# A change to a kernel

A Trainium2 kernel in raw Bass for eight cores. Each change is traced through the code before it is run; then its result is given, and at the end why.

## The inputs

From the reference program:

~~~python
D_MODEL = 1024
BATCH = 8
SEQ = 4096
DEPTH = 1
N_HEADS = 8
HEAD_DIM = 64
D_ATTN = N_HEADS * HEAD_DIM
BLOCK = 256
TOPK = 3
Q_CHUNK = 32
NUM_BUCKETS = 32
MAX_DISTANCE = 128
D_RNN = D_MODEL
RNN_BLOCKS = 16
RNN_BLOCK_DIM = D_RNN // RNN_BLOCKS
CONV_WIDTH = 4
LRU_C = 8.0
D_FF = 4 * D_MODEL
EPS = 1e-6
IN_SPLITS = (D_ATTN, D_ATTN, D_ATTN, D_RNN, D_RNN, D_MODEL, D_MODEL)
D_IN = sum(IN_SPLITS)
kernel_name = "hybrid_moba_rglru_gated_block"
def setup_inputs(seed: int = 0) -> dict:
    key = jax.random.key(seed)
    ks = jax.random.split(key, 20)
    L, D = DEPTH, D_MODEL
    nrm = lambda k, shape, s: jax.random.normal(k, shape, jnp.float32) * s
    u = jax.random.uniform(ks[13], (L, D_RNN), jnp.float32, minval=0.9, maxval=0.999)
    sa = u ** (1.0 / LRU_C)
    lam = jnp.log(sa) - jnp.log1p(-sa)
    return {
        "x": nrm(ks[0], (BATCH, SEQ, D), 1.0),
        "norm1_w": 1.0 + nrm(ks[1], (L, D), 0.02),
        "w_in": nrm(ks[2], (L, D, D_IN), D ** -0.5),
        "b_gate": nrm(ks[3], (L, 2, D), 0.1),
        "q_norm_w": 1.0 + nrm(ks[4], (L, HEAD_DIM), 0.02),
        "k_norm_w": 1.0 + nrm(ks[5], (L, HEAD_DIM), 0.02),
        "rel_bias": nrm(ks[6], (NUM_BUCKETS, N_HEADS), 0.2),
        "conv_w": nrm(ks[7], (L, CONV_WIDTH, D_RNN), CONV_WIDTH ** -0.5),
        "conv_b": nrm(ks[8], (L, D_RNN), 0.02),
        "w_rg_a": nrm(ks[9], (L, RNN_BLOCKS, RNN_BLOCK_DIM, RNN_BLOCK_DIM), RNN_BLOCK_DIM ** -0.5),
        "b_rg_a": nrm(ks[10], (L, D_RNN), 0.1),
        "w_rg_i": nrm(ks[11], (L, RNN_BLOCKS, RNN_BLOCK_DIM, RNN_BLOCK_DIM), RNN_BLOCK_DIM ** -0.5),
        "b_rg_i": nrm(ks[12], (L, D_RNN), 0.1),
        "lru_lambda": lam,
        "w_proj_attn": nrm(ks[14], (L, D_ATTN, D), D_ATTN ** -0.5),
        "w_proj_rnn": nrm(ks[15], (L, D_RNN, D), D_RNN ** -0.5),
        "w_out": nrm(ks[16], (L, D, D), D ** -0.5),
        "norm2_w": 1.0 + nrm(ks[17], (L, D), 0.02),
        "w_ff1": nrm(ks[18], (L, D, D_FF), D ** -0.5),
        "w_ff2": nrm(ks[19], (L, D_FF, D), D_FF ** -0.5),
    }
~~~

## The kernel

This version passes the check below. Parts that the changes do not touch are left out, as marked.

~~~python
import os
import math
import contextlib
import numpy as np
import ml_dtypes
import concourse.bass as bass
import concourse.mybir as mybir
from concourse.bass_utils import run_bass_kernel_spmd
F32 = mybir.dt.float32
BF16 = mybir.dt.bfloat16
AF = mybir.ActivationFunctionType
ALU = mybir.AluOpType
AX = mybir.AxisListType
S, D, NH, DH = 4096, 1024, 8, 64
DIN, DFF = 5632, 4096
NT, CH, NCH, TPC = 32, 512, 8, 4
NB = 16
EPS = 1e-6
NEG = -30000.0
NCORES = 8
class Prog:
    ENGS = ('sync', 'scalar', 'vector', 'gpsimd', 'tensor')
    LAT = 200.0
    def __init__(self):
        self.ops = []
        self.barriers = []
        self.nowaw = set()
        self.fam = []
        self.dbg = None
        self.alias = {}
        self.run = {}
        self.bind = {}
        self.pool = (5, 6, 7)
    def add(self, eng, fn, reads=(), writes=(), dsem=None, cost=100.0, nbytes=0, nowaw=False, fam=None):
        self.ops.append((eng, fn, tuple(reads), tuple(writes), dsem, float(cost), nbytes))
        self.fam.append(fam)
        if nowaw:
            self.nowaw.add(len(self.ops) - 1)
        return len(self.ops) - 1
    def barrier(self):
        self.barriers.append(len(self.ops))
# ... lines 42 to 79 left out
    def _schedule(self, deps, window):
# ... lines 81 to 83 left out
        order = {e: [] for e in self.ENGS}
# ... lines 85 to 89 left out
        LAT = self.LAT
# ... lines 91 to 216 left out
    def emit(self, nc, final_wait_keys=(), window=256):
# ... lines 218 to 220 left out
        order, seg_orders = self._schedule(deps, window)
# ... lines 222 to 239 left out
        def skip(j, i):
            return (ops[j][0] == 'tensor' and ops[i][0] == 'tensor'
                    and ops[j][4] is None and ops[i][4] is None)
# ... lines 243 to 272 left out
        for sname in sem_names:
            sems[sname] = stack.enter_context(nc.semaphore(sname.replace(':', '_')))
# ... lines 275 to 305 left out
                def _(e):
                    run_engine('sync', e)
                @block.scalar
                def _(e):
                    run_engine('scalar', e)
                @block.vector
                def _(e):
                    run_engine('vector', e)
                @block.gpsimd
                def _(e):
                    run_engine('gpsimd', e)
                @block.tensor
                def _(e):
                    run_engine('tensor', e)
class Late:
    def __init__(self, gid, fn):
        self.gid = gid
        self.fn = fn
        self.rep = fn(5)
        self.shape = self.rep.shape
        self.dtype = self.rep.dtype
    def __getitem__(self, k):
        return Late(self.gid, lambda b: self.fn(b)[k])
    def rearrange(self, pat, **kw):
        return Late(self.gid, lambda b: self.fn(b).rearrange(pat, **kw))
class Banks:
    def __init__(self, aps):
        self.aps = aps
    def __getitem__(self, i):
        return self.aps[i] if i < 1000 else Late(i, lambda b: self.aps[b])
class Arena:
    def __init__(self, t, nbytes):
        self.t = t
        self.cap = nbytes
        self.off = 0
    def mark(self):
        return self.off
    def reset(self, m):
        self.off = m
    def at(self, off, free_shape, dtype):
        keep, self.off = self.off, off
        v = self.alloc(free_shape, dtype)
        self.off = keep
        return v
    def alloc(self, free_shape, dtype):
        esz = 4 if dtype == F32 else 2
        nel = 1
        for s_ in free_shape:
            nel *= s_
        nbytes = nel * esz
        off = (self.off + 63) // 64 * 64
        assert off + nbytes <= self.cap, ("arena overflow", off, nbytes, self.cap)
        self.off = off + nbytes
        v = self.t[:, off // 2:(off + nbytes) // 2]
        if dtype == F32:
            v = v.bitcast(F32)
        if len(free_shape) == 2:
            v = v.rearrange("p (a b) -> p a b", a=free_shape[0], b=free_shape[1])
        elif len(free_shape) == 3:
            v = v.rearrange("p (a b c) -> p a b c", a=free_shape[0], b=free_shape[1], c=free_shape[2])
        return v
def _t5_bucket(n):
    n = np.maximum(n, 0)
    nf = np.maximum(n, 1).astype(np.float32)
    large = 16 + (np.log(nf / np.float32(16)) / np.float32(math.log(8.0)) * np.float32(16)).astype(np.int32)
    large = np.minimum(large, 31)
    return np.where(n < 16, n, large)
def _host_consts():
# ... lines 374 to 376 left out
    G = np.zeros((33, 384), np.float32)
# ... lines 378 to 386 left out
    E = np.zeros((NH, 16, S), np.float32)
# ... lines 388 to 401 left out
def build_nc(debug=False, phases=(1, 2, 3)):
    nc = bass.Bass("TRN2", target_bir_lowering=False)
    dt_in = lambda name, shape, dt=F32: nc.dram_tensor(name, list(shape), dt, kind="ExternalInput").ap()
# ... lines 405 to 415 left out
    wrga_d = dt_in("w_rg_a", [16, 64, 64])
    wrgi_d = dt_in("w_rg_i", [16, 64, 64])
    cid_d = dt_in("c_identb", [128, 128], BF16)
    cJ_d = dt_in("c_J", [128, 128], BF16)
    cG_d = dt_in("c_G", [33, 384])
    cE_d = dt_in("c_E", [NH, 16, S], BF16)
    cm_d = dt_in("c_mtab", [128, 512], BF16)
    out_d = nc.dram_tensor("out", [NCH, 8, 128, CH], F32, kind="ExternalOutput").ap()
    dram = lambda name, shape, dt=BF16: nc.dram_tensor(name, list(shape), dt, kind="Internal").ap()
    scr_w = dram("scr_w", [NH, 384])
    scr_k = dram("scr_k", [NH, 80, S])
# ... lines 427 to 437 left out
    P = Prog()
    ARENA_BYTES = 212480
    st = contextlib.ExitStack()
    with st:
        arena_t = st.enter_context(nc.sbuf_tensor("arena", [128, ARENA_BYTES // 2], BF16))
        AR = Arena(arena_t, ARENA_BYTES)
        psum_t = st.enter_context(nc.psum_tensor("bank", [128, 4096], F32))
        bankf = [psum_t[:, i * 512:(i + 1) * 512] for i in range(8)]
        bankb = Banks([b.bitcast(BF16) for b in bankf])
        bankf = Banks(bankf)
        def _fsize(ap):
            n_ = 1
            for d_ in ap.shape[1:]:
                n_ *= d_
            return n_
        def op(eng, meth, reads, writes, cost=None, **kw):
            if cost is None:
                if eng == 'tensor':
                    nmov = _fsize(kw['rhs']) if 'rhs' in kw else 128
                    cost = max(nmov, 128) / 2.4 + 6.0
                    if 'rhs' in kw and kw['rhs'].dtype == F32:
                        cost *= 5
                else:
                    ref_ap = kw.get('out', kw.get('ap', kw.get('in_')))
                    nel = _fsize(ref_ap)
                    if eng == 'scalar':
                        cost = nel * 0.8333 + (98.0 if ref_ap.dtype == BF16 else 170.0)
                        for o_ in ('scale', 'bias'):
                            if o_ in kw and not isinstance(kw[o_], float):
                                cost += 89.0
                    elif eng == 'vector':
                        f_ = 1.04
                        if meth in ('tensor_tensor', 'scalar_tensor_tensor', 'tensor_reduce'):
                            f_ = 1.08
                            if meth == 'tensor_reduce':
                                nel = _fsize(kw['in_'])
                        elif meth == 'tensor_tensor_scan':
                            f_ = 2.2
                        elif kw.get('in_', kw.get('in0', ref_ap)).dtype == BF16 and ref_ap.dtype == BF16:
                            f_ = 0.52
                        cost = nel * f_ + 145.0
                    else:
                        f_ = 2.3 if meth == 'tensor_tensor' else 1.0
                        cost = nel * f_ + 150.0
            fam = None
            if eng == 'scalar' and 'func' in kw:
                fam = {AF.Exp: 'exp', AF.Tanh: 'tanh', AF.Ln: 'ln', AF.Sqrt: 'sqrt'}.get(kw['func'])
            late = [k_ for k_ in kw if isinstance(kw[k_], Late)]
            def go(e):
                a_ = dict(kw)
                for k_ in late:
                    a_[k_] = kw[k_].fn(P.bind[kw[k_].gid])
                return getattr(e, meth)(**a_)
            return P.add(eng, go, reads, writes, cost=cost, fam=fam)
        def dma(q, out, in_, dsem, reads, writes, nowaw=False, run=2048, **kw):
            esz = 4 if in_.dtype == F32 else 2
            nb = esz * in_.shape[0] * _fsize(in_)
            i = P.add(q, lambda e, kw=kw: e.dma_start(out=out, in_=in_, **kw), reads, writes, dsem=dsem,
                      cost=(1200.0 if q == 'gpsimd' else 400.0), nbytes=nb, nowaw=nowaw)
            P.run[i] = run
            return i
        K = 1024
# ... lines 500 to 509 left out
        qkcol = AR.alloc([2], F32)
        qkw = AR.alloc([1], F32)
        ssqk = AR.alloc([2, 16], F32)
        kmsum = AR.alloc([4, 2], F32)
        kmT = AR.alloc([4, 32], BF16)
        gm = AR.alloc([NH, 16], F32)
        top8 = AR.alloc([NH, 8], F32)
        maskb = AR.alloc([NH, 16], BF16)
        wbda = AR.alloc([8, 128], BF16)
        wbdi = AR.alloc([8, 128], BF16)
        sq = AR.alloc([1024], F32)
        nsq = [sq[:, 0:512], sq[:, 512:1024]]
        nacc = [AR.alloc([CH], F32) for _ in range(2)]
        nrs = nacc[0]
        qk = [AR.alloc([512], BF16) for _ in range(2)]
        kst = AR.alloc([4, CH], BF16)
        qst = AR.alloc([4, CH], BF16)
        maskT = AR.alloc([CH], BF16)
        vst = AR.alloc([NH, TPC, 128], BF16)
        NPT = 4
        PT = [AR.alloc([1024], BF16) for _ in range(NPT)]
        NG = 6
        kg = [AR.alloc([1024], BF16) for _ in range(NG)]
        vg = [AR.alloc([1024], BF16) for _ in range(NG)]
        qb = [AR.alloc([CH], BF16) for _ in range(2)]
        oT = [AR.alloc([CH], BF16) for _ in range(2)]
        rden = AR.alloc([CH], F32)
        BT = AR.alloc([NH, 256], BF16)
        hT = AR.alloc([8, CH], BF16)
        r0 = (AR.off + 63) // 64 * 64
        AR.reset(r0)
        NR = 2
        xr, cv, cvb, rr, ii, aa, gq = [], [], [], [], [], [], []
        for _ in range(NR):
            xr.append(AR.alloc([CH + 3], F32))
            cv.append(AR.alloc([CH], F32))
            cvb.append(AR.alloc([CH], BF16))
            rr.append(AR.alloc([CH], F32))
# ... lines 548 to 551 left out
        oaT = AR.alloc([4, CH], BF16)
        t1 = AR.alloc([CH], F32)
        t2 = AR.alloc([CH], F32)
        mT = AR.alloc([8, CH], BF16)
        xres = nsq
        r1 = AR.off
        u0 = (AR.off + 63) // 64 * 64
        AR.reset(u0)
        uT = AR.alloc([32, CH], BF16)
        x1T = AR.at(u0, [8, CH], F32)
        xT = AR.at(u0 + 16 * K, [8, CH], F32)
        hX = AR.at(u0, [8, CH], BF16)
        NWS = 5
        ws = [AR.alloc([4096], BF16) for _ in range(NWS)]
        build_nc.sbuf = (AR.off, ARENA_BYTES)
        xk = lambda m: ['uT%d' % (16 + 2 * m), 'uT%d' % (17 + 2 * m)]
        x1k = lambda m: ['uT%d' % (2 * m), 'uT%d' % (2 * m + 1)]
        hTk = ['hT%d' % i for i in range(8)]
        mTk = ['mT%d' % i for i in range(8)]
        wfree = list(range(NWS))
        wused = {}
        def take(nm, img, n_):
            if nm in wused:
                return wused[nm]
            i = wfree.pop(0)
            wused[nm] = i
            dma('sync', ws[i][:, 0:n_], img, 'ld_ws%d' % i, ['im_' + nm], ['ws%d' % i])
            return i
        def done(nm):
            wfree.append(wused.pop(nm))
        AR.reset(r0)
        stg = [AR.alloc([4096], F32) for _ in range(3)]
        assert AR.off <= r1, (AR.off, r1)
        AR.reset(u0)
        tabx = AR.alloc([NH], F32)
        Gs = AR.alloc([384], F32)
        Js = AR.alloc([128], BF16)
        wrow = AR.alloc([384], BF16)
        hk = AR.alloc([8, 256], BF16)
        for i in range(16):
            P.alias['uT%d' % i] = ['tabx', 'Gs', 'Js', 'wrow', 'hk']
        stk = ['stg%d_%d' % (j, pc) for j in range(3) for pc in range(4)]
        for i in range(NR):
            for nm in ('xr', 'xrh', 'cv', 'cvb', 'rr', 'ii', 'aa', 'gq'):
                P.alias['%s%d' % (nm, i)] = stk
        for nm in ['ornT%d' % i for i in range(8)] + mTk + ['oaT', 't1', 't2']:
            P.alias[nm] = stk
        def xslot(c):
            return (x1T, x1k, 'y') if c == 1 else (xT, xk, 'x')
        def hslot(c):
            return {1: (mT, 'mT'), 2: (hX, 'uT')}.get(c, (hT, 'hT'))
        def load_xT(c, parts=1):
            xt, xkk, nm = xslot(c)
            for pc in range(parts):
                w_ = 8 // parts
                keys = [k_ for m in range(pc * w_, (pc + 1) * w_) for k_ in xkk(m)]
                dma('sync', xt[:, pc * w_:(pc + 1) * w_, :], xT_d[c][:, pc * w_:(pc + 1) * w_, :], nm + 'T%d' % pc, [], keys)
        def load_stage(j):
            for pc in range(4):
                dma('sync', stg[j][:, pc * 1024:(pc + 1) * 1024], wqkv_d[j][:, pc * 1024:(pc + 1) * 1024], 'stg%d_%d' % (j, pc), [], ['stg%d_%d' % (j, pc)])
        def conv_stage(j):
            i = wfree.pop(0)
            wused['qkv%d' % j] = i
            for pc in range(4):
                ce = ('scalar', 'vector')[pc % 2]
                op(ce, 'copy' if ce == 'scalar' else 'tensor_copy', ['stg%d_%d' % (j, pc)], ['ws%d' % i], out=ws[i][:, pc * 1024:(pc + 1) * 1024],
                   in_=stg[j][:, pc * 1024:(pc + 1) * 1024])
        def keep_stage(j):
            i = wused['qkv%d' % j]
            dma('sync', img_qkv[j], ws[i], 'iq%d' % j, ['ws%d' % i], ['im_qkv%d' % j])
        op('vector', 'memset', [], ['tabx'], ap=tabx[32:33, :], constant=NEG)
        op('vector', 'memset', [], ['onesf'], ap=onesf, constant=1.0)
        load_xT(0, 4)
        dma('gpsimd', nwc, nw_d, 'c0b', [], ['nwc'])
        dma('gpsimd', tabx[0:32, :], relb_d, 'c1a', ['tabx'], ['tabx'])
        dma('gpsimd', Gs[0:33, :], cG_d, 'c1b', [], ['Gs'])
        dma('gpsimd', Js, cJ_d, 'c1c', [], ['Js'])
        dma('sync', identb, cid_d, 'c0a', [], ['identb'])
        for j in range(3):
            load_stage(j)
        dma('gpsimd', qkcol, qk_d, 'c0e', [], ['qkcol'])
        dma('gpsimd', mtab, cm_d.rearrange("p (a b c) -> p a b c", a=2, b=16, c=16), 'c0d', [], ['mtab'])
        dma('gpsimd', scr_k[:, 64:80, :], cE_d, 'c4', [], ['kE'])
        dma('gpsimd', pvec, pvec_d.rearrange("p (t j) -> p t j", t=8, j=11), 'c0c', [], ['pvec'])
        op('tensor', 'matmul', ['tabx', 'Gs'], ['B7'], out=bankf[7][0:8, 0:384], lhsT=tabx[0:33, :], rhs=Gs[0:33, :], start=True, stop=True)
        op('vector', 'tensor_copy', ['B7'], ['wrow'], out=wrow[0:8, :], in_=bankf[7][0:8, 0:384])
        dma('gpsimd', scr_w, wrow[0:8, :], 'c2', ['wrow'], ['scr_w'])
        dma('gpsimd', hk, bass.AP(scr_w.tensor, 0, [[1, 128], [384, 8], [1, 256]]), 'c3', ['scr_w'], ['hk'])
        op('gpsimd', 'memset', [], ['vst'], ap=vst.rearrange("p a b c -> p (a b c)"), constant=1.0)
        op('vector', 'memset', [], ['kmT'], ap=kmT.rearrange("p a b -> p (a b)"), constant=0.0)
        op('vector', 'memset', [], ['halo'], ap=halo.rearrange("p a b -> p (a b)"), constant=0.0)
        op('vector', 'memset', [], ['hstate'], ap=hstate, constant=0.0)
        op('gpsimd', 'memset', [], ['wbda'], ap=wbda.rearrange("p a b -> p (a b)"), constant=0.0)
        op('gpsimd', 'memset', [], ['wbdi'], ap=wbdi.rearrange("p a b -> p (a b)"), constant=0.0)
        casts = []
        for src, img, nm, n_ in ((wrnn_d, img_rnn, 'rnn', 4), (wgat_d, img_gat, 'gat', 8), (wout_d, img_o, 'o', 2), (w1_d, img_1, 'w1_', 8), (w2_d, img_2, 'w2_', 8)):
            for i in range(n_):
                casts.append((nm + str(i), src[i][:, :, 0:512], img[i].rearrange("p (a b) -> p a b", b=512)))
        def cast_next(mark=None):
            if casts:
                nm, src, img = casts.pop(0)
                dma('gpsimd', img, src, 'im_' + nm, [mark] if mark else [], ['im_' + nm])
        gctr = [0]
        dctr = [999]
        gset = [(0, 1, 2, 3, 4, 5, 6)]
        pvset = [(4, 5)]
        def gb():
            gctr[0] += 1
            if gset[0] is None:
                dctr[0] += 1
                return dctr[0]
            return gset[0][gctr[0] % len(gset[0])]
        def norm_square(m, src, skeys):
            d_, dk = (nacc[m], 'nacc%d' % m) if m < 2 else (nsq[m % 2], 'nsq%d' % (m % 2))
            op('scalar', 'activation', skeys, [dk], out=d_, in_=src, func=AF.Square)
            if m >= 2:
                op('gpsimd' if m % 2 else 'vector', 'tensor_tensor', ['nacc%d' % (m % 2), dk], ['nacc%d' % (m % 2)], out=nacc[m % 2], in0=nacc[m % 2], in1=d_, op=ALU.add)
        def norm_stat():
            bk = gb()
            op('vector', 'tensor_tensor', ['nacc0', 'nacc1'], ['nacc0'], out=nacc[0], in0=nacc[0], in1=nacc[1], op=ALU.add)
            op('tensor', 'matmul', ['nacc0', 'onesf'], ['B%d' % bk], out=bankf[bk], lhsT=onesf, rhs=nacc[0], start=True, stop=True)
            op('scalar', 'activation', ['B%d' % bk], ['nacc0'], out=nrs, in_=bankf[bk], func=AF.Ln, scale=1.0 / D, bias=EPS)
            op('scalar', 'activation', ['nacc0'], ['nacc0'], out=nrs, in_=nrs, func=AF.Exp, scale=-0.5)
        def norm_apply(m, src, skeys, wcol, dst, dkey):
            op('vector', 'scalar_tensor_tensor', skeys + ['nacc0', 'nwc'], [dkey], out=dst, in0=src, scalar=nwc[:, wcol:wcol + 1], in1=nrs, op0=ALU.mult, op1=ALU.mult)
        def FE_norm(c, first=False):
            L = []
            if not first:
                L.append((0.1, lambda: load_xT(c)))
            for m in range(8):
                L.append((0.1, lambda m=m: norm_square(m, xslot(c)[0][:, m, :], xslot(c)[1](m))))
            L.append((2.5, norm_stat))
            return L
        def FE_apply(c):
            xt, xkk, _ = xslot(c)
            ht, hk_ = hslot(c)
            for m in range(8):
                norm_apply(m, xt[:, m, :], xkk(m), m, ht[:, m, :], hk_ + '%d' % m)
            if c:
                dma('sync', scr_h[c], ht.rearrange("p a b -> p (a b)"), 'sh' + hk_, [hk_ + '%d' % m for m in range(8)], ['scr_h%d' % c])
        fctr = [0]
        def fproj(c, tl, nm):
            ht, hk_ = hslot(c)
            bk = gb()
            w_ = wused[nm]
            for dt_ in range(8):
                op('tensor', 'matmul', [hk_ + '%d' % dt_, 'ws%d' % w_], ['B%d' % bk], out=bankf[bk], lhsT=ht[:, dt_, tl * 128:(tl + 1) * 128],
                   rhs=ws[w_][:, dt_ * 512:(dt_ + 1) * 512], start=(dt_ == 0), stop=(dt_ == 7))
            return bk
        def fnormT(bk):
            i = fctr[0] % 2
            fctr[0] += 1
            sk, qk_k, ss = 'nsq%d' % i, 'qk%d' % i, 'ss%d' % i
            op('scalar', 'activation', ['B%d' % bk], [sk], out=nsq[i], in_=bankf[bk], func=AF.Square)
            op('vector', 'tensor_reduce', [sk], [ss], out=ssqk[:, i, 0:8], in_=nsq[i].rearrange("p (a b) -> p a b", a=8, b=64), axis=AX.X, op=ALU.add)
            op('scalar', 'activation', [ss], [ss], out=ssqk[:, i, 8:16], in_=ssqk[:, i, 0:8], func=AF.Ln, scale=1.0 / DH, bias=EPS)
            op('scalar', 'activation', [ss], [ss], out=ssqk[:, i, 0:8], in_=ssqk[:, i, 8:16], func=AF.Exp, scale=-0.5)
            op('vector', 'tensor_tensor', ['B%d' % bk, ss], [qk_k], out=qk[i].rearrange("p (a b) -> p a b", a=8, b=64),
               in0=bankf[bk].rearrange("p (a b) -> p a b", a=8, b=64), in1=ssqk[:, i, 0:8].unsqueeze(2).to_broadcast([128, 8, 64]), op=ALU.mult)
            bt = gb()
            for pr in range(4):
                op('tensor', 'transpose', [qk_k, 'identb'], ['B%d' % bt], out=bankb[bt][:, pr * 128:(pr + 1) * 128], in_=qk[i][:, pr * 128:(pr + 1) * 128], identity=identb)
            return bt
        def FE_k(c, tl):
            bt = fnormT(fproj(c, tl, 'qkv1'))
            op('vector', 'tensor_scalar', ['B%d' % bt, 'qkw'], ['kst%d' % tl], out=kst[:, :, tl * 128:(tl + 1) * 128],
               in0=bankb[bt][:, 0:512].rearrange("p (a b) -> p a b", a=4, b=128), scalar1=qkw[:, 0:1], scalar2=None, op0=ALU.mult)
            if tl == 3:
                kk = ['kst%d' % i for i in range(4)]
                kd = scr_k.rearrange("(a two) p s -> two p a s", two=2)
                for two in range(2):
                    dma('sync', kd[two][0:64, :, c * CH:(c + 1) * CH], kst[two * 64:two * 64 + 64], 'sk%d' % two, kk, ['dk%d_%d' % (c, two)], run=1024)
                op('vector', 'tensor_reduce', kk, ['kmsum'], out=kmsum, in_=kst.rearrange("p a (b s) -> p a b s", b=2, s=256), axis=AX.X, op=ALU.add)
                for two in range(2):
                    op('vector', 'tensor_scalar', ['kmsum'], ['kmT%d_%d' % (c, two)], out=kmT[two * 64:two * 64 + 64, :, two * 16 + 2 * c:two * 16 + 2 * c + 2],
                       in0=kmsum[two * 64:two * 64 + 64], scalar1=1.0 / 256, scalar2=None, op0=ALU.mult)
        def FE_q(c, tl):
            b = 2 * c + tl // 2
            bt = fnormT(fproj(c, tl, 'qkv0'))
            sl = slice(tl * 128, (tl + 1) * 128)
            op('vector', 'tensor_copy', ['B%d' % bt], ['qst%d' % tl, 'fe%d_%d' % (c, tl)], out=qst[:, :, sl], in_=bankb[bt][:, 0:512].rearrange("p (a b) -> p a b", a=4, b=128))
            if b >= 3:
                bg = gb()
                gk = 'B%d' % bg
                for pr in range(4):
                    op('tensor', 'matmul', ['qst%d' % tl, 'kmT'] + ['kmT%d_%d' % (c_, t_) for c_ in range(NCH) for t_ in range(2)], [gk],
                       out=bankf[bg][:, pr * 32:(pr + 1) * 32], lhsT=qst[:, pr, sl], rhs=kmT[:, pr, :], start=True, stop=True)
                op('vector', 'tensor_tensor', [gk, 'mtab'], ['gm'], out=gm, in0=bankf[bg][:, 0:128].rearrange("p (a b) -> p a b", a=8, b=16),
                   in1=mtab[:, 0, b, :].unsqueeze(1).to_broadcast([128, 8, 16]), op=ALU.add)
                for h in range(NH):
                    op('vector', 'max', ['gm'], ['top8_%d' % h], out=top8[:, h, :], in_=gm[:, h, :])
                op('vector', 'tensor_tensor', ['gm'] + ['top8_%d' % h for h in range(NH)], ['gm'], out=gm, in0=gm,
                   in1=top8[:, :, 2:3].to_broadcast([128, 8, 16]), op=ALU.is_lt)
                op('vector', 'tensor_tensor', ['gm', 'mtab'], ['maskb'], out=maskb, in0=gm,
                   in1=mtab[:, 1, b, :].unsqueeze(1).to_broadcast([128, 8, 16]), op=ALU.mult)
            else:
                op('vector', 'tensor_copy', ['mtab'], ['maskb'], out=maskb, in_=mtab[:, 0, b, :].unsqueeze(1).to_broadcast([128, 8, 16]))
            bg = gb()
            op('tensor', 'transpose', ['maskb', 'identb'], ['B%d' % bg], out=bankb[bg][:, 0:128], in_=maskb.rearrange("p a b -> p (a b)"), identity=identb)
            op('vector', 'tensor_copy', ['B%d' % bg], ['mst%d' % tl], out=maskT[:, sl], in_=bankb[bg][:, 0:128])
            if tl == 3:
                qd = scr_q[c].rearrange("(a two) p s -> two p a s", two=2)
                for two in range(2):
                    dma('sync', qd[two][0:64], qst[two * 64:two * 64 + 64], 'sq%d' % two, ['qst%d' % i for i in range(4)], ['dq%d_%d' % (c, two)], run=1024)
                for h in range(NH):
                    dma('sync', scr_q[c][h][64:80], maskT[h * 16:(h + 1) * 16, :], 'sm%d' % h, ['mst%d' % i for i in range(4)], ['dm%d_%d' % (c, h)], run=1024)
        def FE_v(c, tl):
            bk = fproj(c, tl, 'qkv2')
            op('vector' if tl % 2 else 'scalar', 'tensor_copy' if tl % 2 else 'copy', ['B%d' % bk], ['vst%d' % tl, 'vst'] if False else ['vst%d' % tl], out=vst[:, :, tl, 0:64],
               in_=bankf[bk].rearrange("p (a b) -> p a b", a=8, b=64))
            if tl == 3:
                dma('sync', scr_v.rearrange("h p s -> p h s")[:, :, c * CH:(c + 1) * CH], vst.rearrange("p a b c -> p a (b c)"), 'sv',
                    ['vst'] + ['vst%d' % i for i in range(4)], ['dv%d' % c], run=1024)
        def FE_list(c):
            def go(j, tl):
                take('qkv%d' % j, img_qkv[j], 4096)
                (FE_q, FE_k, FE_v)[j](c, tl)
                if tl == 3 and c >= 2:
                    done('qkv%d' % j)
            return [((2.7, 2.4, 1.8)[j], lambda j=j, tl=tl: go(j, tl)) for j in (1, 0, 2) for tl in range(TPC)]
        sctr = [0]
        pctr = [0]
        uctr = [0]
        pend = []
        def scores(u):
# ... lines 777 to 785 left out
            seen = set()
            for (t, i_, col, q0, bias) in g:
                n = CH - q0
                bk = pr[i_]
                fst = i_ not in seen
                seen.add(i_)
                op('tensor', 'matmul', ['kg%d' % sl[t // 8], 'qb%d' % qs], ['B%d' % bk], out=bankf[bk][:, col:col + n],
                   lhsT=kg[sl[t // 8]][0:80, (t % 8) * 128:(t % 8 + 1) * 128], rhs=qb[qs][0:80, q0:CH], start=fst, stop=(bias is None), skip_group_check=True)
                if bias is not None:
                    bc, bw, b0 = bias
                    op('tensor', 'matmul', ['BT', 'identb'], ['B%d' % bk], out=bankf[bk][:, bc:bc + bw], lhsT=identb,
                       rhs=BT[:, h, b0:b0 + bw], start=False, stop=True, skip_group_check=True)
                used = max(used, i_ * 512 + col + n)
            op('scalar', 'activation', ['B%d' % pr[i_] for i_ in sorted(seen)], [ptk], out=pt[:, 0:used],
               in_=psum_t[:, pr[0] * 512:pr[0] * 512 + used], func=AF.Exp)
        def values(u):
# ... lines 802 to 804 left out
            pt, ptk = u['pt'], u['ptk']
            for mi, (t, i_, col, q0, bias) in enumerate(g):
                n = CH - q0
                op('tensor', 'matmul', [ptk, 'vg%d' % sl[t // 8]], [obk], out=bankf[ob][:, q0:CH], lhsT=vg[sl[t // 8]][:, (t % 8) * 128:(t % 8 + 1) * 128],
# ... lines 809 to 836 left out
        def flush():
            while pend:
                values(pend.pop(0))
        def ATT(c, h):
# ... lines 841 to 850 left out
            L = []
# ... lines 852 to 859 left out
        def ATTs(c, h0, h1):
            return [x_ for h in range(h0, h1) for x_ in ATT(c, h)]
# ... lines 862 to 888 left out
        def rnnB(c, ct):
            r_ = ct % NR
            sfx = '%d' % r_
            for (wb, wk, dst, dk, hb_) in ((wbda, 'wbda', rr[r_], 'rr' + sfx, 0), (wbdi, 'wbdi', ii[r_], 'ii' + sfx, 1)):
                bg = gb()
                op('tensor', 'matmul', ['cvb' + sfx, wk, wk + 'x'], ['B%d' % bg], out=bankf[bg], lhsT=wb[:, ct, :], rhs=cvb[r_], start=True, stop=True)
                op('scalar', 'activation', ['B%d' % bg, 'hbias'], [dk], out=dst, in_=bankf[bg], func=AF.Tanh, scale=0.5, bias=hbias[:, ct, hb_:hb_ + 1])
            op('scalar', 'activation', ['rr' + sfx, 'nsp'], ['aa' + sfx], out=aa[r_], in_=rr[r_], func=AF.Exp, scale=nsp[:, ct, 0:1], bias=nsp[:, ct, 0:1])
            op('scalar', 'activation', ['rr' + sfx, 'nsp'], ['rr' + sfx], out=rr[r_], in_=rr[r_], func=AF.Exp, scale=nsp[:, ct, 1:2], bias=nsp[:, ct, 1:2])
            op('gpsimd', 'tensor_scalar', ['rr' + sfx], ['rr' + sfx], out=rr[r_], in0=rr[r_], scalar1=1.0, scalar2=1.0, op0=ALU.min, op1=ALU.subtract)
        def rnnC(c, ct):
            r_ = ct % NR
            sfx = '%d' % r_
            op('scalar', 'activation', ['rr' + sfx], ['rr' + sfx], out=rr[r_], in_=rr[r_], func=AF.Ln, scale=-0.0625, bias=1e-30)
            op('scalar', 'activation', ['rr' + sfx], ['rr' + sfx], out=rr[r_], in_=rr[r_], func=AF.Exp, scale=0.5)
        def rnnD(c, ct):
            r_ = ct % NR
            sfx = '%d' % r_
            hh_ = xr[r_][:, 0:CH]
            op('vector', 'scalar_tensor_tensor', ['ii' + sfx, 'rr' + sfx], ['ii' + sfx], out=ii[r_], in0=ii[r_], scalar=1.0, in1=rr[r_], op0=ALU.add, op1=ALU.mult)
            op('vector', 'tensor_tensor', ['ii' + sfx, 'cv' + sfx], ['cv' + sfx], out=cv[r_], in0=ii[r_], in1=cv[r_], op=ALU.mult)
            op('vector', 'tensor_tensor_scan', ['aa' + sfx, 'cv' + sfx, 'hstate'], ['xr' + sfx, 'xrh' + sfx], out=hh_, data0=aa[r_], data1=cv[r_],
               initial=hstate[:, ct:ct + 1], op0=ALU.mult, op1=ALU.add)
            op('vector', 'tensor_copy', ['xr' + sfx], ['hstate'], out=hstate[:, ct:ct + 1], in_=xr[r_][:, CH - 1:CH])
            op('gpsimd', 'tensor_tensor', ['xr' + sfx, 'xrh' + sfx, 'gq' + sfx], ['ornT%d' % ct], out=ornT[:, ct, :], in0=hh_,
               in1=gq[r_], op=ALU.mult)
        def RNN(c):
            L = [] if c == 0 else [(0.1, lambda: dma('sync', hT.rearrange("p a b -> p (a b)"), scr_h[c], 'lh', ['scr_h%d' % c], hTk))]
# ... lines 917 to 919 left out
                def s0(p2=p2, a=a, wt=wt):
                    wt.append(take('rnn%d' % p2, img_rnn[p2], 4096))
                    rnnA(c, a, wt[0])
                def s1(p2=p2, b=b, wt=wt):
                    rnnA(c, b, wt[0])
                    done('rnn%d' % p2)
# ... lines 926 to 928 left out
        def gating(c, m):
            wt = take('gat%d' % m, img_gat[m], 28 * 128)
            wk = 'ws%d' % wt
            wv = lambda i: ws[wt][:, i * 128:(i + 1) * 128]
            def proj(i0, n_, rhs, keys):
                bk = gb()
                for kt in range(n_):
                    op('tensor', 'matmul', keys(kt) + [wk], ['B%d' % bk], out=bankf[bk], lhsT=wv(i0 + kt), rhs=rhs[:, kt, :], start=(kt == 0), stop=(kt == n_ - 1))
                return bk
            b1 = proj(0, 8, hT, lambda kt: ['hT%d' % kt])
            op('scalar', 'activation', ['B%d' % b1, 'hbias'], ['t1'], out=t1, in_=bankf[b1], func=AF.Tanh, scale=0.5, bias=hbias[:, m, 2:3])
            b3 = proj(16, 4, oaT, lambda kt: ['oaT'])
            op('vector', 'scalar_tensor_tensor', ['t1', 'B%d' % b3], ['t1'], out=t1, in0=t1, scalar=1.0, in1=bankf[b3], op0=ALU.add, op1=ALU.mult)
            b2 = proj(8, 8, hT, lambda kt: ['hT%d' % kt])
            op('scalar', 'activation', ['B%d' % b2, 'hbias'], ['t2'], out=t2, in_=bankf[b2], func=AF.Tanh, scale=0.5, bias=hbias[:, m, 3:4])
            b4 = proj(20, 8, ornT, lambda kt: ['ornT%d' % kt])
            op('vector', 'scalar_tensor_tensor', ['t2', 'B%d' % b4], ['t2'], out=t2, in0=t2, scalar=1.0, in1=bankf[b4], op0=ALU.add, op1=ALU.mult)
            op('gpsimd', 'tensor_tensor', ['t1', 't2'], ['mT%d' % m], out=mT[:, m, :], in0=t1, in1=t2, op=ALU.add)
            done('gat%d' % m)
        xctr = [0]
        def outproj(c, m):
            wt = take('o%d' % (m // 4), img_o[m // 4], 4096)
            bk = gb()
            for kt in range(8):
                i_ = (m % 4) * 8 + kt
                op('tensor', 'matmul', ['mT%d' % kt, 'ws%d' % wt], ['B%d' % bk], out=bankf[bk], lhsT=ws[wt][:, i_ * 128:(i_ + 1) * 128], rhs=mT[:, kt, :],
                   start=(kt == 0), stop=(kt == 7))
            op('vector', 'scalar_tensor_tensor', ['B%d' % bk] + x1k(m), x1k(m), out=x1T[:, m, :], in0=bankf[bk], scalar=0.5, in1=x1T[:, m, :],
               op0=ALU.mult, op1=ALU.add)
            dma('sync', scr_x[c][m], x1T[:, m, :], 'sx%d' % m, x1k(m), ['dx%d_%d' % (c, m)])
            norm_square(m, x1T[:, m, :], x1k(m))
            if m % 4 == 3:
                done('o%d' % (m // 4))
        def FEC_apply():
            for m in range(8):
                norm_apply(m, x1T[:, m, :], x1k(m), 8 + m, mT[:, m, :], 'mT%d' % m)
        def mlp1(c, f):
            wt = take('w1_%d' % (f // 4), img_1[f // 4], 4096)
            bk = gb()
            for dt_ in range(8):
                i_ = dt_ * 512 + (f % 4) * 128
                op('tensor', 'matmul', ['mT%d' % dt_, 'ws%d' % wt], ['B%d' % bk], out=bankf[bk], lhsT=ws[wt][:, i_:i_ + 128], rhs=mT[:, dt_, :],
                   start=(dt_ == 0), stop=(dt_ == 7))
            rl, rk = ((t1, 't1'), (t2, 't2'))[f % 2]
            op('scalar', 'activation', ['B%d' % bk], [rk], out=rl, in_=bankf[bk], func=AF.Relu)
            op('gpsimd' if f % 3 == 2 else 'vector', 'tensor_tensor', [rk], ['uT%d' % f], out=uT[:, f, :], in0=rl, in1=rl, op=ALU.mult)
            if f % 4 == 3:
                done('w1_%d' % (f // 4))
        def mlp2(c, m):
            wt = take('w2_%d' % m, img_2[m], 4096)
            sl = xctr[0] % 2
            xctr[0] += 1
            dma('sync', xres[sl], scr_x[c][m], 'lx%d' % sl, ['dx%d_%d' % (c, m)], ['nsq%d' % sl])
            bk = gb()
            for f in range(32):
                op('tensor', 'matmul', ['uT%d' % f, 'ws%d' % wt], ['B%d' % bk], out=bankf[bk], lhsT=ws[wt][:, f * 128:(f + 1) * 128], rhs=uT[:, f, :],
                   start=(f == 0), stop=(f == 31))
            op('vector', 'tensor_tensor', ['B%d' % bk, 'nsq%d' % sl], ['nsq%d' % sl], out=xres[sl], in0=bankf[bk], in1=xres[sl], op=ALU.add)
            dma('sync', out_d[c][m], xres[sl], 'so_%d' % sl, ['nsq%d' % sl], ['out%d_%d' % (c, m)])
            done('w2_%d' % m)
        W2F = 0.35
        def run(*lists):
            lists = [l for l in lists if l]
            tot = [sum(x_[0] for x_ in l) for l in lists]
            acc = [0.0] * len(lists)
            pos = [0] * len(lists)
            while True:
                live = [i for i in range(len(lists)) if pos[i] < len(lists[i])]
                if not live:
                    break
                i = min(live, key=lambda i: (acc[i] + 0.5 * lists[i][pos[i]][0]) / tot[i])
                w_, fn = lists[i][pos[i]]
                fn()
                acc[i] += w_
                pos[i] += 1
        op('vector', 'scalar_tensor_tensor', ['qkcol'], ['qkw'], out=qkw, in0=qkcol[:, 0:1], scalar=DH ** -0.5,
           in1=qkcol[:, 1:2], op0=ALU.mult, op1=ALU.mult)
        run(FE_norm(0, True))
        FE_apply(0)
        for j in range(3):
            conv_stage(j)
        for g in range(4):
            bk = gb()
            op('tensor', 'matmul', ['hk', 'Js'], ['B%d' % bk], out=bankf[bk], lhsT=Js, rhs=hk[:, 2 * g:2 * g + 2, :],
               start=True, stop=True)
            op('vector', 'tensor_copy', ['B%d' % bk], ['BT'], out=BT[:, 2 * g:2 * g + 2, :],
               in_=bankf[bk].rearrange("p (a b) -> p a b", a=2, b=256))
        gset[0] = (0, 1, 2, 3, 4, 5, 6)
        nx = FE_norm(1) + [(0.5, lambda: FE_apply(1))]
        L = FE_list(0)
        for i_ in range(12):
            L[i_][1]()
            if nx:
                nx.pop(0)[1]()
            if 4 <= i_ < 8:
                cast_next('fe0_%d' % (i_ - 4))
        while nx:
            nx.pop(0)[1]()
        op('scalar', 'activation', ['pvec'], ['tmp8'], out=tmp8, in_=pvec[:, :, 7], func=AF.Exp, scale=-1.0)
        op('scalar', 'activation', ['tmp8'], ['tmp8'], out=tmp8, in_=tmp8, func=AF.Ln, bias=1.0)
        op('vector', 'tensor_scalar', ['tmp8'], ['nsp'], out=nsp[:, :, 0], in0=tmp8, scalar1=-4.0, scalar2=None, op0=ALU.mult)
        op('vector', 'tensor_scalar', ['tmp8'], ['nsp'], out=nsp[:, :, 1], in0=tmp8, scalar1=-8.0, scalar2=None, op0=ALU.mult)
        for jj, src in enumerate((5, 6, 8, 9)):
            op('vector', 'tensor_scalar', ['pvec'], ['hbias'], out=hbias[:, :, jj], in0=pvec[:, :, src], scalar1=0.5, scalar2=None, op0=ALU.mult)
        for wsrc, wdst, nm in ((wrga_d, wbda, 'wbda'), (wrgi_d, wbdi, 'wbdi')):
            v = wsrc.rearrange("(t two) d e -> two d t e", two=2)
            dma('gpsimd', wdst[0:64, :, 0:64], v[0], nm, [nm], [nm])
            dma('gpsimd', wdst[64:128, :, 64:128], v[1], nm + 'x', [nm], [nm + 'x'])
        gset[0] = (6, 7, 2, 3)
        al = []
        for h in range(NH):
            al += ATT(0, h)
            if h:
                al.append((0.01, lambda h=h: cast_next('att0_%d' % (h - 1))))
        run(al, FE_norm(2) + [(0.5, lambda: FE_apply(2))] + FE_list(1) + [(0.1, lambda: [keep_stage(j) for j in range(3)])], RNN(0))
        flush()
        cast_next('att0_7')
        gset[0] = None
        pvset[0] = (4,)
# ... lines 1048 to 1050 left out
        def att_upto(frac):
            nonlocal spent
            L = []
            while units and spent + 0.5 * wts[0] <= frac * 280.0:
                c, h = units.pop(0)
                spent += wts.pop(0)
                L += ATT(c, h)
            return L
        for j in range(NCH):
            cn = j + 3
            L = [(0.1, lambda: dma('sync', oaT.rearrange("p a b -> p (a b)"), scr_o[j], 'loa', ['scr_o%d_%d' % (j, i) for i in range(4)], ['oaT']))]
            fn_ = FE_norm(cn) if cn < NCH else []
            G = []
            for m in range(8):
                G.append((6.1, lambda m=m: gating(j, m)))
                if j == 0:
                    G.append((0.01, lambda m=m: (cast_next('mT%d' % m), cast_next('mT%d' % m))))
                G += fn_[2 * m:2 * m + 2] if m < 7 else fn_[14:]
            if j == 0:
                run(L + G, FE_list(2), att_upto(0.25 / 7.0))
                L = []
            else:
                L += G
            if cn < NCH:
                L.append((0.5, lambda: FE_apply(cn)))
            L.append((0.1, lambda: dma('sync', x1T, xT_d[j], 'lx1%d' % (j % 2), [], [k_ for m in range(8) for k_ in x1k(m)])))
# ... lines 1077 to 1084 left out
            M = [(1.75, lambda f=f: mlp1(j, f)) for f in range(32)] + [(7.0, lambda m=m: mlp2(j, m)) for m in range(8)]
            if j == 0:
                while casts:
                    cast_next()
            run(att_upto((j + 1) / 7.0), M, side)
            if not units:
                flush()
        assert not casts
        P.emit(nc, final_wait_keys=['out%d_%d' % (c, m) for c in range(NCH) for m in range(8)])
        if P.dbg is not None:
            for kk, v in sorted(P.dbg.items(), key=lambda t: -t[1])[:40]:
# ... lines 1096 to 1098 left out
def _prep_inputs(inputs):
# ... lines 1100 to 1115 left out
    shared["qk_col"] = f(np.tile(np.stack([f(inputs["q_norm_w"][0]), f(inputs["k_norm_w"][0])], axis=1), (2, 1)))
# ... lines 1117 to 1125 left out
    for nm in ("w_rnn", "w_gat", "w_o", "w_1", "w_2"):
# ... lines 1127 to 1130 left out
def kernel(**inputs):
    x = np.asarray(inputs["x"], dtype=np.float32)
    shared = _prep_inputs(inputs)
    nc = build_nc()
    in_maps = []
    for i in range(NCORES):
        m = dict(shared)
        m["xT"] = np.ascontiguousarray(x[i].reshape(NCH, CH, 8, 128).transpose(0, 3, 2, 1))
        in_maps.append(m)
    res = run_bass_kernel_spmd(nc, in_maps, core_ids=list(range(NCORES)))
    outs = [np.asarray(r["out"], dtype=np.float32).transpose(0, 3, 1, 2).reshape(S, D) for r in res.results]
    return np.stack(outs, axis=0)
~~~

## The check

Each version is built for the chip and then run in the instruction-level simulator with its race detector on. The run must end, and the outputs must be finite and agree with the reference within bounds. A version can fail by a data race, a semaphore race, a deadlock, NaN or inf, wrong values, a read of memory that it has not written, or a refusal by the build. The simulator fills memory that was never written with NaN and refuses most reads of bytes that still belong to an earlier tile.

## Change 1, to the kernel above

~~~diff
--- before.py
+++ after.py
@@ -631,18 +631,21 @@
             load_stage(j)
         dma('gpsimd', qkcol, qk_d, 'c0e', [], ['qkcol'])
         dma('gpsimd', mtab, cm_d.rearrange("p (a b c) -> p a b c", a=2, b=16, c=16), 'c0d', [], ['mtab'])
-        dma('gpsimd', scr_k[:, 64:80, :], cE_d, 'c4', [], ['kE'])
         dma('gpsimd', pvec, pvec_d.rearrange("p (t j) -> p t j", t=8, j=11), 'c0c', [], ['pvec'])
         op('tensor', 'matmul', ['tabx', 'Gs'], ['B7'], out=bankf[7][0:8, 0:384], lhsT=tabx[0:33, :], rhs=Gs[0:33, :], start=True, stop=True)
         op('vector', 'tensor_copy', ['B7'], ['wrow'], out=wrow[0:8, :], in_=bankf[7][0:8, 0:384])
-        dma('gpsimd', scr_w, wrow[0:8, :], 'c2', ['wrow'], ['scr_w'])
-        dma('gpsimd', hk, bass.AP(scr_w.tensor, 0, [[1, 128], [384, 8], [1, 256]]), 'c3', ['scr_w'], ['hk'])
+        op('gpsimd', 'memset', [], ['wbda'], ap=wbda.rearrange("p a b -> p (a b)"), constant=0.0)
+        op('gpsimd', 'memset', [], ['wbdi'], ap=wbdi.rearrange("p a b -> p (a b)"), constant=0.0)
         op('gpsimd', 'memset', [], ['vst'], ap=vst.rearrange("p a b c -> p (a b c)"), constant=1.0)
         op('vector', 'memset', [], ['kmT'], ap=kmT.rearrange("p a b -> p (a b)"), constant=0.0)
         op('vector', 'memset', [], ['halo'], ap=halo.rearrange("p a b -> p (a b)"), constant=0.0)
         op('vector', 'memset', [], ['hstate'], ap=hstate, constant=0.0)
-        op('gpsimd', 'memset', [], ['wbda'], ap=wbda.rearrange("p a b -> p (a b)"), constant=0.0)
-        op('gpsimd', 'memset', [], ['wbdi'], ap=wbdi.rearrange("p a b -> p (a b)"), constant=0.0)
+        for wsrc, wdst, nm in ((wrga_d, wbda, 'wbda'), (wrgi_d, wbdi, 'wbdi')):
+            v = wsrc.rearrange("(t two) d e -> two d t e", two=2)
+            dma('gpsimd', wdst[0:64, :, 0:64], v[0], nm, [nm], [nm])
+            dma('gpsimd', wdst[64:128, :, 64:128], v[1], nm + 'x', [nm], [nm + 'x'])
+        dma('gpsimd', scr_w, wrow[0:8, :], 'c2', ['wrow'], ['scr_w'])
+        dma('gpsimd', scr_k[:, 64:80, :], cE_d, 'c4', ['wrow'], ['kE'])
         casts = []
         for src, img, nm, n_ in ((wrnn_d, img_rnn, 'rnn', 4), (wgat_d, img_gat, 'gat', 8), (wout_d, img_o, 'o', 2), (w1_d, img_1, 'w1_', 8), (w2_d, img_2, 'w2_', 8)):
             for i in range(n_):
@@ -661,11 +664,11 @@
                 dctr[0] += 1
                 return dctr[0]
             return gset[0][gctr[0] % len(gset[0])]
-        def norm_square(m, src, skeys):
+        def norm_square(m, src, skeys, alone=False):
             d_, dk = (nacc[m], 'nacc%d' % m) if m < 2 else (nsq[m % 2], 'nsq%d' % (m % 2))
             op('scalar', 'activation', skeys, [dk], out=d_, in_=src, func=AF.Square)
             if m >= 2:
-                op('gpsimd' if m % 2 else 'vector', 'tensor_tensor', ['nacc%d' % (m % 2), dk], ['nacc%d' % (m % 2)], out=nacc[m % 2], in0=nacc[m % 2], in1=d_, op=ALU.add)
+                op('gpsimd' if m % 2 and not alone else 'vector', 'tensor_tensor', ['nacc%d' % (m % 2), dk], ['nacc%d' % (m % 2)], out=nacc[m % 2], in0=nacc[m % 2], in1=d_, op=ALU.add)
         def norm_stat():
             bk = gb()
             op('vector', 'tensor_tensor', ['nacc0', 'nacc1'], ['nacc0'], out=nacc[0], in0=nacc[0], in1=nacc[1], op=ALU.add)
@@ -679,7 +682,7 @@
             if not first:
                 L.append((0.1, lambda: load_xT(c)))
             for m in range(8):
-                L.append((0.1, lambda m=m: norm_square(m, xslot(c)[0][:, m, :], xslot(c)[1](m))))
+                L.append((0.1, lambda m=m: norm_square(m, xslot(c)[0][:, m, :], xslot(c)[1](m), c <= 1)))
             L.append((2.5, norm_stat))
             return L
         def FE_apply(c):
@@ -714,7 +717,7 @@
             return bt
         def FE_k(c, tl):
             bt = fnormT(fproj(c, tl, 'qkv1'))
-            op('vector', 'tensor_scalar', ['B%d' % bt, 'qkw'], ['kst%d' % tl], out=kst[:, :, tl * 128:(tl + 1) * 128],
+            op('vector', 'tensor_scalar', ['B%d' % bt, 'qkw'], ['kst%d' % tl] + (['kf0'] if c + tl == 0 else []), out=kst[:, :, tl * 128:(tl + 1) * 128],
                in0=bankb[bt][:, 0:512].rearrange("p (a b) -> p a b", a=4, b=128), scalar1=qkw[:, 0:1], scalar2=None, op0=ALU.mult)
             if tl == 3:
                 kk = ['kst%d' % i for i in range(4)]
@@ -943,7 +946,7 @@
             op('scalar', 'activation', ['B%d' % b2, 'hbias'], ['t2'], out=t2, in_=bankf[b2], func=AF.Tanh, scale=0.5, bias=hbias[:, m, 3:4])
             b4 = proj(20, 8, ornT, lambda kt: ['ornT%d' % kt])
             op('vector', 'scalar_tensor_tensor', ['t2', 'B%d' % b4], ['t2'], out=t2, in0=t2, scalar=1.0, in1=bankf[b4], op0=ALU.add, op1=ALU.mult)
-            op('gpsimd', 'tensor_tensor', ['t1', 't2'], ['mT%d' % m], out=mT[:, m, :], in0=t1, in1=t2, op=ALU.add)
+            op('gpsimd', 'tensor_tensor', ['t1', 't2'], ['mT%d' % m, 'gm%d_%d' % (c, m)], out=mT[:, m, :], in0=t1, in1=t2, op=ALU.add)
             done('gat%d' % m)
         xctr = [0]
         def outproj(c, m):
@@ -1007,12 +1010,13 @@
         FE_apply(0)
         for j in range(3):
             conv_stage(j)
-        for g in range(4):
-            bk = gb()
-            op('tensor', 'matmul', ['hk', 'Js'], ['B%d' % bk], out=bankf[bk], lhsT=Js, rhs=hk[:, 2 * g:2 * g + 2, :],
-               start=True, stop=True)
-            op('vector', 'tensor_copy', ['B%d' % bk], ['BT'], out=BT[:, 2 * g:2 * g + 2, :],
-               in_=bankf[bk].rearrange("p (a b) -> p a b", a=2, b=256))
+        def flip():
+            for g in range(4):
+                bk = gb()
+                op('tensor', 'matmul', ['hk', 'Js'], ['B%d' % bk], out=bankf[bk], lhsT=Js, rhs=hk[:, 2 * g:2 * g + 2, :],
+                   start=True, stop=True)
+                op('vector', 'tensor_copy', ['B%d' % bk], ['BT'], out=BT[:, 2 * g:2 * g + 2, :],
+                   in_=bankf[bk].rearrange("p (a b) -> p a b", a=2, b=256))
         gset[0] = (0, 1, 2, 3, 4, 5, 6)
         nx = FE_norm(1) + [(0.5, lambda: FE_apply(1))]
         L = FE_list(0)
@@ -1020,8 +1024,15 @@
             L[i_][1]()
             if nx:
                 nx.pop(0)[1]()
+            if i_ == 1:
+                dma('gpsimd', hk, bass.AP(scr_w.tensor, 0, [[1, 128], [384, 8], [1, 256]]), 'c3', ['scr_w'], ['hk'])
+                for _ in range(4):
+                    cast_next('kf0')
             if 4 <= i_ < 8:
                 cast_next('fe0_%d' % (i_ - 4))
+                cast_next('fe0_%d' % (i_ - 4))
+            if i_ == 8:
+                flip()
         while nx:
             nx.pop(0)[1]()
         op('scalar', 'activation', ['pvec'], ['tmp8'], out=tmp8, in_=pvec[:, :, 7], func=AF.Exp, scale=-1.0)
@@ -1030,10 +1041,6 @@
         op('vector', 'tensor_scalar', ['tmp8'], ['nsp'], out=nsp[:, :, 1], in0=tmp8, scalar1=-8.0, scalar2=None, op0=ALU.mult)
         for jj, src in enumerate((5, 6, 8, 9)):
             op('vector', 'tensor_scalar', ['pvec'], ['hbias'], out=hbias[:, :, jj], in0=pvec[:, :, src], scalar1=0.5, scalar2=None, op0=ALU.mult)
-        for wsrc, wdst, nm in ((wrga_d, wbda, 'wbda'), (wrgi_d, wbdi, 'wbdi')):
-            v = wsrc.rearrange("(t two) d e -> two d t e", two=2)
-            dma('gpsimd', wdst[0:64, :, 0:64], v[0], nm, [nm], [nm])
-            dma('gpsimd', wdst[64:128, :, 64:128], v[1], nm + 'x', [nm], [nm + 'x'])
         gset[0] = (6, 7, 2, 3)
         al = []
         for h in range(NH):
@@ -1064,7 +1071,7 @@
             for m in range(8):
                 G.append((6.1, lambda m=m: gating(j, m)))
                 if j == 0:
-                    G.append((0.01, lambda m=m: (cast_next('mT%d' % m), cast_next('mT%d' % m))))
+                    G.append((0.01, lambda m=m: (cast_next('gm0_%d' % m), cast_next('gm0_%d' % m))))
                 G += fn_[2 * m:2 * m + 2] if m < 7 else fn_[14:]
             if j == 0:
                 run(L + G, FE_list(2), att_upto(0.25 / 7.0))
~~~

### Trace

1. The hunks in order.
   - Prologue: the `c4` DMA to `scr_k` moves down and gains the read `wrow`. The `wbda`/`wbdi` memsets move up and their four block loads follow. `c2` (`scr_w`) moves down. The `c3` load of `hk` is gone from here.
   - `norm_square` gains `alone`; with it the odd accumulations go to vector, for c <= 1.
   - `FE_k(0, 0)` also writes the key `kf0`.
   - `gating` also writes `gm{c}_{m}`.
   - The bias flip (reads `hk`, `Js`; writes PSUM banks and `BT`) becomes `flip()`.
   - In the `FE_list(0)` loop, `c3` and four casts are issued at i_ = 1, two casts per trip at 4..7, and `flip()` at 8.
   - The later `wbda`/`wbdi` loads are removed, and phase j = 0 casts use the marks `gm0_m`.

2. Moved gate-weight loads. Both memsets precede the loads and write `wbda` and `wbdi`. Each first load reads and writes `nm`; the second reads `nm` and writes `nm + 'x'`. Who writes before `rnnB` reads? Its matmul reads `wk` and `wk + 'x'`, and both now have earlier writers. The two loads fill disjoint partition halves, 0:64 and 64:128. This closes.

3. `c4` and `c2`. `wrow` is written by the vector copy from B7, then read by `c2`. `c4` takes `cE_d` and only borrows `wrow` as a timing mark; the key `kE` is still produced before chunk 0 attention. Its bytes `scr_k[:, 64:80, :]` are disjoint from rows 0:64 stored by `FE_k`. Harmless.

4. `alone`. Vector `tensor_tensor` on two fp32 SBUF operands with fp32 output is legal, and the keys `nacc0/1`, `nsq0/1` are unchanged. The sum is the same. Closes.

5. Cast marks. `FE_list(0)` starts with j = 1, so L[0] is `FE_k(0, 0)` and writes `kf0` before i_ = 1 reads it. `fe0_0`..`fe0_3` are written by `FE_q` at trips 4..7, each before its two casts. The list has 4+8+2+8+8 = 30 entries: 4 + 8 + 8 consume 20, and phase 0 takes the remaining 10 through `gm0_0`..`gm0_4`, after which `cast_next` finds an empty list. `img_rnn` 0..3 go out at i_ = 1, before `RNN(0)`. Each `gm0_m` is written in `gating(0, m)` ahead of its casts. Closes.

6. Where does `hk` live? After `AR.reset(u0)` the arena is handed out relative to u0:
   - `tabx` 0..32
   - `Gs` 64..1600
   - `Js` 1600..1856
   - `wrow` 1856..2624
   - `hk` 2624..6720 (8*256*2 = 4096 bytes)

   `x1T = AR.at(u0, [8, CH], F32)` covers 0..16384, with slice m at 2048*m. So `Js` lies in x1T slice 0, and `hk` lies in slices 1, 2 and 3. The old program read `Js` and `hk` for the last time before `FE_norm(1)` began.

7. Does `FE_norm(1)` use x1T? `xslot(1)` returns `(x1T, x1k, 'y')`. Its first item is `load_xT(1)`, one DMA on sync writing all 16 KiB per partition under the keys uT0..uT15.
   - Trip i_ = 0: L[0], then `nx.pop(0)` runs `load_xT(1)`.
   - Trip 1: L[1], then `norm_square(0)`, then the gpsimd DMA `c3` writes `hk`.
   - Trips 2..8: `norm_square(1)` to `norm_square(7)`; `flip()` comes after the one at trip 8.
   - Trip 9: `norm_stat`. `FE_apply(1)` comes at trip 10.

   In program order `hk` is therefore written over x1T slices 1..3 after the chunk-1 load, and `flip()` reads `Js` after the load has replaced it.

8. Does something order the two DMAs? `P.alias['uT%d'] = ['tabx', 'Gs', 'Js', 'wrow', 'hk']` points from uT to the setup names; there is no `P.alias['hk']`. `_deps` is left out, so how the alias is applied is not printed. Two readings are possible.
   - A uT access waits for earlier accesses of the listed names. At trip 0 no access of `hk` has been recorded. `c3` names only `scr_w` and `hk`, and so waits for `c2` alone. The load waits for readers of `wrow`, which is also `c2`. The two DMAs then become ready at the same event, one on sync and one on gpsimd, with no wait between them.
   - A uT access is recorded as an access of every listed name. Then `c3` would wait for the load, but all of uT0..uT15 would serialise against each other. The same table form for `xr0` and `xr1` against the `stk` keys would serialise both RNN slots, which defeats the double buffering.

   The first reading fits the shape of the program far better.

9. Does the hardware order them anyway? They are DMAs from different issuing engines. The Trainium skill's DMA page states that only a wait on the completion semaphore orders one DMA after another, and that nothing orders DMAs across the 16 engines. The writes to bytes 2624..6720 are therefore unordered under the first reading.

10. The same question for `Js`. The flip matmul reads `Js` and `hk`. Its printed keys tie it to the `c1c` load and to `c3`, not to `load_xT(1)`. A chain through PSUM bank reuse and vector order might place it after the load. Either way the bytes are at stake: after the load they hold fp32 x data, half of it mantissa bits read as bf16. Some such halves have an all-ones exponent, which would put NaN into `BT`. That outcome needs the race to be absent or unreported.

11. Even when everything is serialised in program order, `norm_square(1)` to `norm_square(3)` and `FE_apply(1)` would take bias rows in place of x for chunk 1, so no printed schedule gives right results in that order. An order with `c3` and the flip before the load is not requested by any printed key.

12. Forecast. The overlap of `hk`/`Js` with x1T is certain from the byte offsets and the trip order. What is met first is most likely the unordered pair of DMA writes to u0+2624..u0+6720, reported as a data race. NaN by way of a destroyed `Js` is second, if `_deps` serialises both directions; plain wrong values are third.

Verdict before the run: it fails with a data race (chance of passing: 3 in 100).

### Result

The version failed with a data race.

~~~text
RaceCondition: Single-core race (core 0)
WRITE(arena) without proper synchronization with prior op WRITE(arena) that updates d_c3 to 16, but this WRITE only waited on d_c3 >= 0. Both are SDMA packets (numbered per (queue, engine) ring, over the whole run, in the order their producers registered them): prior is packets on SWDGE queue 0 (qPoolDynamic) engines 0,1,2,3,4,5,6,7,8,9,10,11,12,13,14,15 (#13 on engine 0); current is packets on HWDGE queue of SP (qSPDynamicHW) engines 0,1,2,3,4,5,6,7,8,9,10,11,12,13,14,15 (#18 on engine 0): different DMA queues, and nothing but a waited semaphore orders packets across queues. Remedy: wait the  [cut]
Prior Instruction I-12064 :  PL DMACopy out=[dt.bfloat16@arena_set+70592:[[106240, 128], [256, 8], [1, 256]]] in=[dt.bfloat16@scr_w_set:[[1, 128], [384, 8], [1, 256]]] queue=qPoolDynamic mode=Copy oob_is_err=True cce_op=AluOpType.bypass single_packet=False ant_dge_precooked=False  update:S[d_c3]+=16
Current Instruction I-76 :  SP DMACopy out=[dt.float32@arena_set+34640:[[53120, 128], [1, 4096]]] in=[dt.float32@xT_set+524288:[[4096, 128], [1, 4096]]] queue=qSPDynamicHW mode=Copy oob_is_err=True cce_op=AluOpType.bypass single_packet=False ant_dge_precooked=True  update:S[d_yT0]+=16
~~~

## Trying a fix

Step 8's first reading holds. Current I-76 is `load_xT(1)`, from byte 34640*4 = 138560; prior I-12064 is `c3`, from 70592*2 = 141184, 2624 bytes in: `hk` inside `x1T`. Both `hk` and `Js` must outlive that load, so they need `ws[4]`, idle until `RNN(0)`.

~~~diff
--- before.py
+++ after.py
@@ -586,9 +586,9 @@
         tabx = AR.alloc([NH], F32)
         Gs = AR.alloc([384], F32)
-        Js = AR.alloc([128], BF16)
+        Js = ws[4][:, 2048:2176]
         wrow = AR.alloc([384], BF16)
-        hk = AR.alloc([8, 256], BF16)
+        hk = ws[4][:, 0:2048].rearrange("p (a b) -> p a b", a=8, b=256)
         for i in range(16):
-            P.alias['uT%d' % i] = ['tabx', 'Gs', 'Js', 'wrow', 'hk']
+            P.alias['uT%d' % i] = ['tabx', 'Gs', 'wrow']
         stk = ['stg%d_%d' % (j, pc) for j in range(3) for pc in range(4)]
         for i in range(NR):
@@ -1014,5 +1014,5 @@
             for g in range(4):
                 bk = gb()
-                op('tensor', 'matmul', ['hk', 'Js'], ['B%d' % bk], out=bankf[bk], lhsT=Js, rhs=hk[:, 2 * g:2 * g + 2, :],
+                op('tensor', 'matmul', ['hk', 'Js', 'ws4'], ['B%d' % bk], out=bankf[bk], lhsT=Js, rhs=hk[:, 2 * g:2 * g + 2, :],
                    start=True, stop=True)
                 op('vector', 'tensor_copy', ['B%d' % bk], ['BT'], out=BT[:, 2 * g:2 * g + 2, :],
~~~

`conv_stage` takes slots 0 to 2 and no printed line takes slot 4 before `flip()`. The tables fill 2176 of its 4096 elements. The flip matmuls wait for `c1c` and `c3` and read the key `ws4`, so the first weight load into that slot waits for them. `tabx`, `Gs` and `wrow` stay under `x1T`, but their last uses precede `load_xT(1)`. The remaining risk is a second fault of the moved casts or a left-out user of slot 4. Chance of passing: 88 in 100.

The patched version failed with a data race.

~~~text
RaceCondition: Single-core race (core 0)
WRITE(arena) without proper synchronization with prior op WRITE(arena) which is Pool instruction #14, but this WRITE is only synchronized with Pool instructions through #4.
Prior Instruction I-12048 :  PL Memset out=[dt.bfloat16@arena_set+13920:[[106240, 128], [1, 4096]]] mode=Const constant=16256  update:S[e_gpsimd]++1
Current Instruction I-2885 : ACT TensorCopy out=[dt.bfloat16@arena_set+13920:[[106240, 128], [512, 8], [1, 64]]] in=[dt.float32@bank_set+512:[[4096, 128], [1, 512]]]  update:S[e_scalar]++1
~~~

### A second try, on top of the first

The first fault is gone: I-76 and `c3` no longer appear, and a second, hidden fault shows. Prior I-12048, Pool instruction #14, is the `vst` memset: 4096 elements, 16256 being bf16 1.0. Current I-2885 is the ACT copy of `FE_v` at `tl` 0: eight runs of 64, step 4*128 = 512, from the same +13920, synchronized with Pool only through #4. The memset writes `vst`; the copy names `B` and `vst0` alone, so no key joins them. Likely ACT's waits for the Pool accumulations in `norm_square` covered the gap, and `alone` removed those. The copy must read `vst`; that also covers the vector copies of odd `tl`. The `kmT` memset and the slice writes of `FE_k` have the same slip on one engine and get the read too.

~~~diff
--- before.py
+++ after.py
@@ -727,5 +727,5 @@
                 op('vector', 'tensor_reduce', kk, ['kmsum'], out=kmsum, in_=kst.rearrange("p a (b s) -> p a b s", b=2, s=256), axis=AX.X, op=ALU.add)
                 for two in range(2):
-                    op('vector', 'tensor_scalar', ['kmsum'], ['kmT%d_%d' % (c, two)], out=kmT[two * 64:two * 64 + 64, :, two * 16 + 2 * c:two * 16 + 2 * c + 2],
+                    op('vector', 'tensor_scalar', ['kmsum', 'kmT'], ['kmT%d_%d' % (c, two)], out=kmT[two * 64:two * 64 + 64, :, two * 16 + 2 * c:two * 16 + 2 * c + 2],
                        in0=kmsum[two * 64:two * 64 + 64], scalar1=1.0 / 256, scalar2=None, op0=ALU.mult)
         def FE_q(c, tl):
@@ -761,5 +761,5 @@
         def FE_v(c, tl):
             bk = fproj(c, tl, 'qkv2')
-            op('vector' if tl % 2 else 'scalar', 'tensor_copy' if tl % 2 else 'copy', ['B%d' % bk], ['vst%d' % tl, 'vst'] if False else ['vst%d' % tl], out=vst[:, :, tl, 0:64],
+            op('vector' if tl % 2 else 'scalar', 'tensor_copy' if tl % 2 else 'copy', ['B%d' % bk, 'vst'], ['vst%d' % tl], out=vst[:, :, tl, 0:64],
                in_=bankf[bk].rearrange("p (a b) -> p a b", a=8, b=64))
             if tl == 3:
~~~

Each copy into `vst` now waits for the memset, so the ones cannot land over the values and the detector sees the order. Nothing else writes `vst` or `kmT` as whole keys, so the added reads make no cycle and do not serialise the chunks. The earlier move to `ws[4]` stays. What remains is another order that rested on the removed Pool accumulations in a left-out line, such as those for `halo`. Chance of passing: 85 in 100.

The patched version passed the check.

The run confirms the two repairs together, not on a chip. The `vst` read cures a real missing order. No run tested the `kmT` read alone; both its accesses are on vector, and it may be more order than needed. The move to `ws[4]` gives up overlap: the first weight load there waits for `flip()`. "so they need `ws[4]`" is too strong: bytes idle until `flip()` would do. Blaming `alone` guesses at left-out wait code.

## Why change 1 failed

The rule comes from the first message, "nothing but a waited semaphore orders packets across queues", and the Trainium skill's DMA page agrees. In the old kernel the `hk` load and the flip stood before the chunk-1 load, and the alias from the uT keys ordered that load after them. The alias works one way: it finds no access of `hk` that comes later in the program.

The second fault has the same root in another form. Engines run unsynchronized, so two writes of the same bytes from Pool and ACT need an order made of waits, direct or through a chain. The printed keys request one directly only where both operations name a key or an alias links their keys. The `vst` memset and the `FE_v` copies shared none. Before the change their order was a by-product of other waits, likely those on the odd accumulations.

A chip would be harmed too: bias rows or chunk 1 of x can be overwritten, and a late memset can put ones over values of v (not run).

The trace in hindsight. The forecast was right. Steps 6 to 9 decided it: the offsets, the trip order and the missing wait. Step 8 is false in one detail: "The load waits for readers of `wrow`, which is also `c2`". In the new code `c4` reads `wrow` as well, so the load has at least two such readers, and "ready at the same event" does not follow. The first result settles step 8's doubt, since under the second reading `c3` would have waited for the load. Step 4 tested only operands and keys and then wrote "Closes". It did not ask which orders had rested on the odd accumulations. The second run shows that the order of `FE_v`'s copy after the `vst` memset was missing; that `alone` removed it is likely, not shown. Step 10's NaN did not appear in any run, and the patched version keeps `Js` away from `x1T`.

To carry over. When a load or its last reader moves later past the first load of a buffer sharing its bytes, recompute the byte ranges and check that neither is overwritten while it is still to be read, and that a key, an alias or a chain of waits orders the pair in the new direction too. When an operation moves to another engine, look for accesses to shared bytes, at least one of them a write, whose keys never meet and whose order may have rested on its waits.
